# A change to a kernel

A Trainium2 kernel in Tile. Each change is traced through the code before it is run; then its result is given, and at the end why.

## The inputs

From the reference program:

~~~python
D_MODEL = 2048
BATCH = 1
SEQ = 256
DEPTH = 2
N_MIXERS = 2
HEAD_DIM = 128
EPS = 1e-6
FOX_HEADS = D_MODEL // HEAD_DIM
FOX_BLOCK = 128
DIL_PATTERNS = ((128, 1), (512, 4), (2048, 16))
N_GROUPS = len(DIL_PATTERNS)
DIL_SPAN = 128
DIL_HEADS = D_MODEL // (2 * HEAD_DIM)
DIL_V_DIM = D_MODEL // DIL_HEADS
ALIBI_MAX_EXP = 8.0
D_FF = 4 * D_MODEL
N_FOX_LAYERS = (DEPTH + 1) // 2
N_DIL_LAYERS = DEPTH // 2
kernel_name = "fox_dilated_hybrid_trunk"
_drawn_inputs = setup_inputs
def setup_inputs(seed: int = 0) -> dict:
    key = jax.random.key(seed)
    ks = jax.random.split(key, 16)
    D = D_MODEL
    nrm = lambda k, shape, fan_in: jax.random.normal(k, shape, jnp.float32) * fan_in ** -0.5
    x = jax.random.normal(ks[0], (BATCH, SEQ, D), jnp.float32)
    fox_qkv = nrm(ks[1], (N_FOX_LAYERS, D, 3 * FOX_HEADS * HEAD_DIM), D)
    fox_fg = 0.1 * nrm(ks[2], (N_FOX_LAYERS, D, FOX_HEADS), D)
    fox_w_in = jnp.concatenate([fox_qkv, fox_fg], axis=-1)
    fox_b_f = 3.0 + 0.1 * jax.random.normal(ks[3], (N_FOX_LAYERS, FOX_HEADS), jnp.float32)
    fox_q_gain = 1.0 + 0.02 * jax.random.normal(ks[4], (N_FOX_LAYERS, HEAD_DIM), jnp.float32)
    fox_k_gain = 1.0 + 0.02 * jax.random.normal(ks[5], (N_FOX_LAYERS, HEAD_DIM), jnp.float32)
    fox_w_out = nrm(ks[6], (N_FOX_LAYERS, FOX_HEADS * HEAD_DIM, D), FOX_HEADS * HEAD_DIM)
    dil_cols = 2 * N_GROUPS * DIL_HEADS * HEAD_DIM + DIL_HEADS * DIL_V_DIM
    dil_w_in = nrm(ks[7], (N_DIL_LAYERS, D, dil_cols), D)
    dil_q_gain = 1.0 + 0.02 * jax.random.normal(ks[8], (N_DIL_LAYERS, N_GROUPS, HEAD_DIM), jnp.float32)
    dil_k_gain = 1.0 + 0.02 * jax.random.normal(ks[9], (N_DIL_LAYERS, N_GROUPS, HEAD_DIM), jnp.float32)
    dil_w_out = nrm(ks[10], (N_DIL_LAYERS, DIL_HEADS * DIL_V_DIM, D), DIL_HEADS * DIL_V_DIM)
    mix_norm_g = 1.0 + 0.02 * jax.random.normal(ks[11], (DEPTH, D), jnp.float32)
    mlp_norm_g = 1.0 + 0.02 * jax.random.normal(ks[12], (DEPTH, D), jnp.float32)
    mlp_w_up = nrm(ks[13], (DEPTH, D, D_FF), D)
    mlp_w_down = nrm(ks[14], (DEPTH, D_FF, D), D_FF)
    return {"x": x, "fox_w_in": fox_w_in, "fox_b_f": fox_b_f, "fox_q_gain": fox_q_gain,
            "fox_k_gain": fox_k_gain, "fox_w_out": fox_w_out, "dil_w_in": dil_w_in,
            "dil_q_gain": dil_q_gain, "dil_k_gain": dil_k_gain, "dil_w_out": dil_w_out,
            "mix_norm_g": mix_norm_g, "mlp_norm_g": mlp_norm_g,
            "mlp_w_up": mlp_w_up, "mlp_w_down": mlp_w_down}
def setup_inputs(seed=0):
    import zlib
    import numpy as np
    out = dict(_drawn_inputs(seed))
    spreads = {}
    factors = {'fox_b_f': 23.272,
     'fox_q_gain': 8.0,
     'fox_k_gain': 8.0,
     'dil_q_gain': 8.0,
     'dil_k_gain': 8.0,
     'mix_norm_g': 4.687}
    for name, (base, spread) in spreads.items():
        noise = np.random.default_rng([zlib.crc32(name.encode()), seed]).standard_normal(out[name].shape)
        drawn = base * np.exp(spread * noise) if base else spread * noise
        out[name] = __import__('jax').numpy.asarray(drawn.astype(out[name].dtype))
    for name, factor in factors.items():
        out[name] = (out[name] * factor).astype(out[name].dtype)
    return out
~~~

## The kernel

This version passes the check below. Parts that the changes do not touch are left out, as marked.

~~~python
import math
from contextlib import ExitStack
import concourse.bass as bass
import concourse.tile as tile
from concourse import mybir
from concourse.masks import make_identity
from concourse._compat import with_exitstack
F32 = mybir.dt.float32
F32R = mybir.dt.float32r
I32 = mybir.dt.int32
AF = mybir.ActivationFunctionType
ALU = mybir.AluOpType
AX = mybir.AxisListType
PSUM = bass.MemoryType.PSUM
P = 128
D = 2048
S = 256
NT = S // P
NC = 512
NX = D // NC
KC = D // P
DFF = 4 * D
FH = 16
DH = 8
EPS = 1e-6
BIG = 1e30
SCALE = 128.0 ** -0.5
DILATION = (1, 4, 16)
SPAN = 128
N_SLOPES = 3 * DH
RAW_BUFS = 5
W_BUFS = 5
W_SUB = 2
RAW_SUB = 2
PARTS = ((0, 12), (12, 16))
OUT_PARTS = ((0, 12), (12, 14), (14, 16))
S_BUFS = 5
class Jobs:
    def __init__(self):
        self.now = 0
        self.live = []
        self.done = set()
        self.running = False
        self.each_step = None
    def spawn(self, gen):
        self.live.append([self.now, None, gen])
        if not self.running:
            self._run()
    def _run(self):
# ... lines 50 to 63 left out
        self.running = False
    def tick(self):
        self.now += 1
        self._run()
        self.each_step()
    def need(self, key):
        tries = 0
        while key not in self.done:
            self.tick()
            tries += 1
            assert tries < 10000, key
@with_exitstack
def trunk(ctx: ExitStack, tc, x, fox_w_in, fox_b_f, fox_q_gain, fox_k_gain, fox_w_out, dil_w_in,
          dil_q_gain, dil_k_gain, dil_w_out, mix_norm_g, mlp_norm_g, mlp_w_up, mlp_w_down, out):
    nc = tc.nc
    jobs = Jobs()
    pinned = {}
    def clear(steps):
        return steps + (jobs.now + steps + 1) % 2
    def pin():
        traced = nc.cur_bb.bb.instructions
        at = len(traced)
        while at and traced[at - 1] is not pinned["last"]:
            at -= 1
        for i in traced[at:]:
            before = pinned.get(i.engine)
            if before is not None:
                tc.add_manual_dep(
# ... lines 92 to 96 left out
    const = ctx.enter_context(tc.tile_pool(name="const", bufs=1))
    act = ctx.enter_context(tc.tile_pool(name="act", bufs=1))
    wpool = ctx.enter_context(tc.tile_pool(name="wpool", bufs=1))
    work = ctx.enter_context(tc.tile_pool(name="work", bufs=1))
    small = ctx.enter_context(tc.tile_pool(name="small", bufs=8))
    dram = ctx.enter_context(tc.tile_pool(name="dram", bufs=1, space=bass.MemoryType.DRAM))
    ps_acc = ctx.enter_context(tc.tile_pool(name="ps_acc", bufs=4, space=PSUM))
    ps_tp = ctx.enter_context(tc.tile_pool(name="ps_tp", bufs=2, space=PSUM))
    ps_sc = ctx.enter_context(tc.tile_pool(name="ps_sc", bufs=2, space=PSUM))
    warm = small.tile([P, 1], F32, tag="warm", name="warm", bufs=1)
    pinned["last"] = nc.gpsimd.memset(warm, 0.0).ins
    jobs.each_step = pin
    ident = const.tile([P, P], F32, name="ident")
    make_identity(nc, ident)
    mhalf = const.tile([P, 8], F32, name="mhalf")
    nc.gpsimd.memset(mhalf, -0.5)
    spare = ps_acc.tile([P, NC], F32, tag="acc", name="spare")
    zeros = work.tile([P, NC], F32R, tag="w", name="zeros", bufs=6)
    nc.vector.memset(zeros.bitcast(F32), 0.0)
    def wake(times):
        for _ in range(times):
            nc.tensor.matmul(spare, zeros[:, 0:P], zeros, start=True, stop=True)
    wake(6)
    gain = const.tile([P, 4 * KC + 8], F32, name="gain")
    MLP_G, FOX_G, DIL_G = 2 * KC, 4 * KC, 4 * KC + 2
    def gain_rows(name, sources):
        rows = work.tile([2 * KC, P], F32, tag="s", name=name, bufs=S_BUFS)
        at = 0
        for src in sources:
            nc.sync.dma_start(rows[at:at + src.shape[0], :], src)
            at += src.shape[0]
        return rows[0:at, :]
    def gain_columns(name, rows, at):
        n = rows.shape[0]
        ps = ps_tp.tile([P, 512], F32, tag="tp", name=f"ps_{name}")
        nc.tensor.transpose(ps[:, :n], rows, ident[:n, :n])
        nc.vector.tensor_copy(gain[:, at:at + n], ps[:, :n])
    per_chunk = "l (c p) -> (l c) p"
    xt = [act.tile([P, NT, NC], F32, tag=f"x{n}", name=f"x{n}") for n in range(NX)]
    xv = x[0].rearrange("(t p) d -> p t d", p=P)
    bf = const.tile([P, FH], F32, name="bf")
    wfs = work.tile([P, KC, 2 * FH], F32R, tag="t1", name="wfs")
    tables = {}
    def distances():
        di = work.tile([P, 3 * P], I32, tag="s", name="di", bufs=S_BUFS)
        nc.gpsimd.iota(di[:, 0:P], pattern=[[-1, P]], base=0, channel_multiplier=1)
        nc.gpsimd.iota(di[:, P:3 * P], pattern=[[-1, 2 * P]], base=P, channel_multiplier=1)
        return di
    def more_constants():
        yield 5
        wf = work.tile([P, KC, FH], F32, tag="t2", name="wf")
        nc.sync.dma_start(wf, fox_w_in[0][:, 3 * D:3 * D + FH].rearrange("(c p) n -> p c n", p=P))
        nc.sync.dma_start(bf, fox_b_f.to_broadcast([P, FH]))
        qk_rows = gain_rows("g_qk", [fox_q_gain, fox_k_gain, dil_q_gain[0], dil_k_gain[0]])
        mlp_rows = gain_rows("g_mlp", [mlp_norm_g.rearrange(per_chunk, p=P)])
        di = distances()
        yield 9
        nc.scalar.copy(wfs[:, :, 0:FH], wf)
        nc.vector.tensor_sub(wfs[:, :, FH:2 * FH], wf, wfs[:, :, 0:FH].bitcast(F32))
        jobs.done.add("wf")
        yield 1
        gain_columns("g_qk", qk_rows, FOX_G)
        for c in (FOX_G, DIL_G, DIL_G + 1, DIL_G + 2):
            nc.vector.tensor_scalar_mul(gain[:, c:c + 1], gain[:, c:c + 1], SCALE)
        yield 1
        gain_columns("g_mlp", mlp_rows, MLP_G)
        yield 1
        mask = work.tile([P, 3 * P], F32, tag="t0", name="mask")
        nc.vector.tensor_copy(mask, di)
        nc.vector.tensor_scalar(mask, mask, 0.0, None, ALU.is_ge)
        nc.vector.tensor_scalar(mask, mask, BIG, -BIG, ALU.mult, ALU.add)
        tables["mask"] = mask
        jobs.done.add("mask")
    def dilation_tables():
        yield 40
        di = distances()
        yield 4
        df = work.tile([P, 3 * P], F32, tag="s", name="df", bufs=S_BUFS)
        nc.vector.tensor_copy(df, di)
        for g, r in enumerate(DILATION):
            t = work.tile([P, 3 * P], F32, tag=f"t{g}", name=f"dist{g}")
            ok = work.tile([P, 3 * P], F32, tag="s", name=f"ok{g}", bufs=S_BUFS)
            nc.vector.tensor_scalar(ok, df, 0.0, None, ALU.is_ge)
            nc.vector.tensor_scalar(t, df, float(SPAN * r), None, ALU.is_le)
            nc.vector.tensor_mul(ok, ok, t)
            yield 4
            if r > 1:
                ri = work.tile([P, 3 * P], I32, tag="s", name=f"ri{g}", bufs=S_BUFS)
                nc.vector.tensor_scalar(ri, di, r - 1, None, ALU.bitwise_and)
                nc.vector.tensor_copy(t, ri)
                nc.vector.tensor_scalar(t, t, 0.0, None, ALU.is_equal)
                nc.vector.tensor_mul(ok, ok, t)
                yield 4
            nc.vector.tensor_mul(t, df, ok)
            nc.vector.tensor_scalar(ok, ok, -BIG, BIG, ALU.mult, ALU.add)
            nc.vector.tensor_add(t, t, ok)
            tables[g] = t
            jobs.done.add(("table", g))
            yield 4
    plan = []
    def add(w, rows, cols):
        for r in range(rows[0], rows[1], RAW_SUB * P):
            plan.append((w, r, cols))
    def add_group(*chunks, parts=PARTS):
        for a, b in parts:
            for w, cols in chunks:
                add(w, (a * P, b * P), cols)
    def add_out(w):
        add_group(*((w, [(n * NC, NC)]) for n in range(3)), parts=OUT_PARTS)
        for n in range(3, NX):
            add(w, (0, D), [(n * NC, NC)])
# ... lines 208 to 211 left out
    def add_mlp(l):
        for b in range(4):
            if b == 0:
                add_group(*((mlp_w_up[l], [(n * NC, NC)]) for n in range(2)))
            for n in range(0 if b else 2, 4):
                add(mlp_w_up[l], (0, D), [(b * D + n * NC, NC)])
            down = mlp_w_down[l][b * D:(b + 1) * D]
            add_group(*((down, [(n * NC, NC)]) for n in range(2)))
            for n in range(2, NX):
                add(down, (0, D), [(n * NC, NC)])
    add_mlp(0)
    for q4 in range(4):
        heads = [[(c, 2 * P), (3 * DH * P + c, 2 * P)] for c in (g * DH * P + q4 * 2 * P for g in range(3))]
        value = [(6 * DH * P + q4 * NC, NC)]
        if q4 == 0:
            add_group((dil_w_in[0], value), (dil_w_in[0], heads[0]))
        for cols in heads[1:] if q4 == 0 else heads + [value]:
# ... lines 229 to 232 left out
    def move(dst, src):
        nc.sync.dma_start(dst, src)
    def hold(whole):
        if "paced" in issued:
            nc.gpsimd.memset(whole, 0.0)
    state = {"raw": 0, "split": 0}
    raws, splits = [], []
    def load():
        i = state["raw"]
        if i >= len(plan):
            return
        w, r, cols = plan[i]
        t = wpool.tile([P, RAW_SUB, NC], F32, tag="raw", name=f"raw{i}", bufs=RAW_BUFS)
        at = 0
        for c, width in cols:
            src = w[r:r + RAW_SUB * P, c:c + width].rearrange("(c p) n -> p c n", p=P)
            hold(t)
            nc.sync.dma_start(t[:, :, at:at + width], src)
            at += width
        raws.append(t)
        state["raw"] += 1
    def split(parts=(slice(0, W_SUB),)):
        i = state["split"]
        if i >= len(plan):
            return
        hi = wpool.tile([P, W_SUB, NC], F32R, tag="wh", name=f"wh{i}", bufs=W_BUFS)
        lo = wpool.tile([P, W_SUB, NC], F32R, tag="wl", name=f"wl{i}", bufs=W_BUFS)
        splits.append((hi, lo))
        state["split"] += 1
        for part in parts:
            split_part(i, part)
        if parts:
            next_load()
    def split_part(i, part):
        raw, (hi, lo) = raws[i], splits[i]
        nc.scalar.copy(hi[:, part, :], raw[:, part, :])
        nc.vector.tensor_sub(lo[:, part, :], raw[:, part, :], hi[:, part, :].bitcast(F32))
    def next_load():
        if state["raw"] == state["split"] + RAW_BUFS - 1:
            load()
    def in_turn(w, apart=NC // 2):
        return w.rearrange("p (b h n) -> p b n h", n=apart, h=2)
    def by_column(acc, apart=NC // 2):
        return acc.rearrange("p (b n h) -> p b h n", n=apart, h=2)
    def halves(t, apart=NC // 2):
        return t.rearrange("p (b h n) -> p b h n", n=apart, h=2)
    used = [0]
    def sums(pool=ps_acc, tag="acc"):
        return [pool.tile([P, NC], F32, tag=tag, name=f"acc{used[0]}_{t}") for t in range(NT)]
    def product_steps(acc, keys, lhs, steps):
        for k in steps:
            jobs.need(keys(k))
            i = k % W_SUB
            hi, lo = (in_turn(w[:, i, :]) for w in splits[used[0]])
            ah, al = lhs(k)
            for t in range(NT):
                tok = slice(t * P, (t + 1) * P)
                first, last = k == 0, k == KC - 1
                nc.tensor.matmul(acc[t], ah[:, tok], hi, start=first, stop=False)
                nc.tensor.matmul(acc[t], ah[:, tok], lo, start=False, stop=False)
                nc.tensor.matmul(acc[t], al[:, tok], hi, start=False, stop=last)
            if i == W_SUB - 1:
                used[0] += 1
                if "opening" not in issued:
                    split()
            jobs.tick()
    def product(keys, lhs, post):
        acc = sums()
        product_steps(acc, keys, lhs, range(KC))
        jobs.spawn(post(acc))
    def in_group(new, steps, posts, parts=PARTS):
        banks = []
        for a, b in parts:
            for n, post in enumerate(posts):
                if a == 0:
                    banks.append(new(n))
                steps(banks[n], range(a, b))
                if b == KC:
                    jobs.spawn(post(banks[n]))
    def last_product(keys, lhs, ready):
        parts = [(0, slice(0, NC)), (1, slice(0, S)), (1, slice(S, NC))]
        acc = sums() + [ps_tp.tile([P, NC], F32, tag="tp", name="last")]
# ... lines 315 to 335 left out
    hT = {}
    rstd = {}
    def norm_begin(tag):
        rstd[tag] = small.tile([P, NT], F32, tag="rstd", name=f"rstd_{tag}", bufs=2)
        hT[tag] = [None] * (KC // 2)
        return small.tile([P, NT, NX], F32, tag="ssp", name=f"ssp_{tag}", bufs=2)
    def transposed_by_dma(tag, col, n):
        tiles = []
        for t in range(NT):
            if tag != "n2" and n == 2:
                if t == 0:
                    both = work.tile([P, 3, 3 * P], F32, tag="sd", name=f"turned_{tag}_{n}", bufs=1)
                tile_ = both.rearrange("p a b -> p (a b)")[:, t * NC:(t + 1) * NC]
            else:
                tile_ = work.tile([P, NC], F32, tag="w", name=f"turned_{tag}_{n}_{t}", bufs=6)
            blocks = dram.tile([4, 32, 4, P], F32, tag="blocks", name=f"blocks_{tag}_{n}_{t}", bufs=4)
# ... lines 352 to 358 left out
        for tile_, blocks in tiles:
            move(tile_, blocks.rearrange("j c i x -> (j c) (i x)"))
        yield 11 if n else 9
        for half in range(2):
            pr = n * 2 + half
            both = act.tile([P, 2, 2, S], F32R, tag="hT", name=f"hT_{tag}_{pr}", bufs=KC // 2)
            for i in range(2):
                gc = gain[:, col + pr * 2 + i:col + pr * 2 + i + 1]
                for t in range(NT):
                    src = tiles[t][0].rearrange("p (i b r) -> p b i r", i=4, b=4)[:, half * 2 + i]
                    hi, lo = (both[:, i, x, t * P:(t + 1) * P].rearrange("p (i r) -> p i r", i=4) for x in range(2))
                    nc.scalar.activation(hi, src, AF.Copy, scale=gc)
                    nc.vector.scalar_tensor_tensor(lo, src, gc, hi.bitcast(F32), ALU.mult, ALU.subtract)
            hT[tag][pr] = both
            jobs.done.add((tag, pr))
            yield 1
    def norm_chain(tag, col, n, ssp, wait, later):
        yield wait
        if tag != "n0":
            yield from transposed_by_dma(tag, col, n)
        else:
            for half in range(2):
                pr = n * 2 + half
                both = act.tile([P, 2, 2, S], F32R, tag="hT", name=f"hT_{tag}_{pr}", bufs=KC // 2)
                for i, (pool, of) in enumerate(((ps_tp, "tp"), (ps_sc, "sc"))):
                    pt = pool.tile([P, S], F32, tag=of, name=f"ptx_{tag}_{pr}_{i}")
                    c = (half * 2 + i) * P
                    for t in range(NT):
                        nc.tensor.transpose(pt[:, t * P:(t + 1) * P], xt[n][:, t, c:c + P], ident)
                    gc = gain[:, col + pr * 2 + i:col + pr * 2 + i + 1]
                    nc.scalar.activation(both[:, i, 0, :], pt, AF.Copy, scale=gc)
                    nc.vector.scalar_tensor_tensor(both[:, i, 1, :], pt, gc, both[:, i, 0, :].bitcast(F32),
                                                   ALU.mult, ALU.subtract)
                hT[tag][pr] = both
                jobs.done.add((tag, pr))
                yield 1 if n < 2 else 2
        yield later
        for t in range(NT):
            junk = work.tile([P, NC], F32, tag="vw", name=f"junk_{tag}_{n}_{t}", bufs=1)
            nc.scalar.activation(junk, xt[n][:, t, :], AF.Square, accum_out=ssp[:, t, n:n + 1])
        jobs.done.add((tag, "n", n))
        if n == NX - 1:
            for m in range(NX):
                yield (tag, "n", m)
            ms = small.tile([P, NT], F32, tag="ms", name=f"ms_{tag}", bufs=2)
            rstd[tag, 2] = small.tile([P, NT], F32, tag="rstd2", name=f"rstd2_{tag}", bufs=2)
            nc.vector.tensor_reduce(ms, ssp, AX.X, ALU.add)
            nc.vector.tensor_scalar(ms, ms, 1.0 / D, EPS, ALU.mult, ALU.add)
            nc.gpsimd.tensor_tensor(rstd[tag], ms, mhalf[:, :NT], ALU.pow)
            nc.vector.tensor_mul(rstd[tag, 2], rstd[tag], rstd[tag])
            jobs.done.add((tag, "rstd"))
    def lhs_h(tag):
        def get(k):
            both = hT[tag][k // 2]
            return both[:, k % 2, 0, :], both[:, k % 2, 1, :]
        return get
    def keys_h(tag):
        return lambda k: (tag, k // 2)
    def qk_chain(acc, tag, key, parts):
        yield (tag, "rstd")
        sq = []
        for t in range(NT):
            s = work.tile([P, NC], F32, tag="w", name=f"sq_{key}_{t}", bufs=6)
            nc.scalar.activation(halves(s), by_column(acc[t]), AF.Square, scale=rstd[tag][:, t:t + 1])
            sq.append(s)
        ss = small.tile([P, NT, 4], F32, tag="ss", name=f"ss_{key}")
        for t in range(NT):
            nc.vector.tensor_reduce(ss[:, t, :], sq[t].rearrange("p (h d) -> p h d", h=4), AX.X, ALU.add)
        nc.vector.tensor_scalar(ss, ss, 1.0 / P, EPS, ALU.mult, ALU.add)
        rq = small.tile([P, NT, 4], F32, tag="rq", name=f"rq_{key}")
        nc.gpsimd.tensor_tensor(rq, ss, mhalf.rearrange("p (t h) -> p t h", t=NT), ALU.pow)
        yield 4
        qn, turns = [], []
        for t in range(NT):
            nc.vector.tensor_scalar_mul(rq[:, t, :], rq[:, t, :], rstd[tag][:, t:t + 1])
            q = work.tile([P, 4, P], F32, tag="w", name=f"qn_{key}_{t}", bufs=6)
            nc.vector.tensor_mul(q.rearrange("p (h g) d -> p h g d", h=2),
                                 acc[t].rearrange("p (g d h) -> p h g d", h=2, g=2),
                                 rq[:, t, :].rearrange("p (h g) -> p h g", h=2).unsqueeze(3).to_broadcast([P, 2, 2, P]))
            turned = sq[t].rearrange("p (j h r) -> p j h r", j=4, h=4)
            nc.vector.transpose(turned.rearrange("p j h r -> p h j r"), q.rearrange("p h (j c) -> p h j c", c=32))
            blocks = dram.tile([4, 32, 4, P], F32, tag="blocks", name=f"blocks_{key}_{t}", bufs=4)
            for i in range(4):
                move(blocks[:, :, i, :].rearrange("j c x -> c j x"), sq[t][32 * i:32 * i + 32].rearrange("p (j x) -> p j x", j=4))
            qn.append(q)
            turns.append(blocks)
            yield 2
        yield 1
        for t in range(NT):
            yield 2 * t
            move(qn[t], turns[t].rearrange("j c i x -> (j c) (i x)").rearrange("p (h d) -> p h d", h=4))
        yield clear(6)
        for t in range(NT):
            subs = []
            for n, (c, nh, gcol, (whole, hi, lo)) in enumerate(parts):
                keys = hi.shape[2] == S
                src = qn[t].rearrange("p i (h r) -> p h i r", h=4)[:, c // P:c // P + nh]
                to = sq[0].rearrange("p (n i x) -> p n i x", n=2, i=2)[:, n] if t else whole
                nc.scalar.activation(to.rearrange("p h (i r) -> p h i r", i=4), src, AF.Copy, scale=gain[:, gcol:gcol + 1])
                if t == 0 and not keys:
                    continue
                at = slice(t * P, (t + 1) * P) if keys else slice(0, P)
                a, b = (x[:, :, at].rearrange("p i (h n) -> p i h n", h=2) for x in (hi, lo))
                of = to.rearrange("p i (n h) -> p i h n" if keys else "p i (h n) -> p i h n", h=2)
                nc.scalar.copy(a, of)
                subs.append((b, of, a))
            yield 2
            for b, of, a in subs:
                nc.vector.tensor_sub(b, of, a.bitcast(F32))
        jobs.done.add(key)
    def v_chain(acc, tag, key, dst):
        yield (tag, "rstd")
        whole, v_hi, v_lo = dst
        by_rstd = [rstd[tag][:, t:t + 1] for t in range(NT)]
        nc.scalar.activation(halves(v_hi), by_column(acc[0]), AF.Copy, scale=by_rstd[0])
        nc.scalar.activation(halves(whole), by_column(acc[1]), AF.Copy, scale=by_rstd[1])
        yield 1
        nc.vector.scalar_tensor_tensor(halves(v_lo), by_column(acc[0]), by_rstd[0], halves(v_hi).bitcast(F32),
                                       ALU.mult, ALU.subtract)
        jobs.done.add(key)
    oT = {}
    def by_token(po):
        return po[:, 0:S].rearrange("p (n b) -> p b n", b=2)
    def pv(pt_sb, vt, cols, o_hi, o_lo, name, apart):
        for i, c in enumerate(cols):
            if i:
                yield 1
            po = ps_sc.tile([P, 512], F32, tag="sc", name=f"po_{name}_{i}")
# ... lines 487 to 495 left out
    def p_turned(p, name, landing):
        turned = work.tile([P, 4, 3, 32], F32, tag="s", name=f"turned_{name}", bufs=S_BUFS)
        nc.vector.transpose(turned.rearrange("p j b r -> p b j r"), p.rearrange("p (b j c) -> p b j c", b=3, c=32))
        blocks = dram.tile([4, 32, 4, 3 * 32], F32, tag="pblocks", name=f"pblocks_{name}", bufs=4)
        for i in range(4):
            move(blocks[:, :, i, :].rearrange("j c x -> c j x"),
                 turned[32 * i:32 * i + 32].rearrange("p j b r -> p j (b r)"))
        yield 5
        move(turned.rearrange("p i b r -> p (i b r)"), blocks.rearrange("j c i x -> (j c) (i x)"))
        yield clear(landing)
        return turned
    def p_split(turned, name):
        p_hi, p_lo = (work.tile([P, S], F32R, tag=f"pT{x}", name=f"pT{x}_{name}", bufs=1) for x in "hl")
        first = turned.rearrange("p i b r -> p b i r")[:, 0:2]
        hi, lo = (x.rearrange("p (b i r) -> p b i r", b=2, i=4) for x in (p_hi, p_lo))
        nc.scalar.copy(hi, first)
        yield 2
        nc.vector.tensor_sub(lo, first, hi.bitcast(F32))
        return p_hi, p_lo, turned[:, :, 2, :]
    def heads_pair(name, slot, keys):
        whole = work.tile([P, 2, P], F32, tag=f"qkw{slot}", name=f"{name}w", bufs=1)
        hi, lo = (work.tile([P, 2, S if keys else P], F32R, tag=f"{'k' if keys else 'q'}{x}{slot}",
                            name=f"{name}{x}", bufs=1) for x in "hl")
        return whole, hi, lo
    def values(name):
        whole = work.tile([P, NC], F32, tag="vw", name=f"{name}w", bufs=1)
        v_hi, v_lo = (work.tile([P, NC], F32R, tag=f"v{x}", name=f"{name}{x}", bufs=1) for x in "hl")
        return whole, v_hi, v_lo
    def scores(ps, t, q, k, i):
        (q_whole, q_hi, q_lo), (k_whole, k_hi, k_lo) = q, k
        if t == 0:
            nc.tensor.matmul(ps[:, 0:P], q_whole[:, i, :], k_whole[:, i, :], start=True, stop=True)
            return
        for x, (a, b) in enumerate(((q_hi, k_hi), (q_hi, k_lo), (q_lo, k_hi))):
            nc.tensor.matmul(ps[:, P:3 * P], a[:, i, :], in_turn(b[:, i, :], P // 2), start=x == 0, stop=x == 2)
    c_q = const.tile([P, NT, FH], F32, name="c_q")
    negc = dram.tile([FH, 3 * P], F32, tag="negc", name="negc", bufs=1)
    def gate(tag):
        pf = ps_sc.tile([2 * FH, 2 * S], F32, tag="sc", name="pf")
        for k in range(KC):
            both = hT[tag][k // 2][:, k % 2]
            nc.tensor.matmul(pf, wfs[:, k, :], both.rearrange("p x s -> p (x s)"), start=k == 0, stop=k == KC - 1)
        jobs.spawn(gate_chain(tag, pf))
    def gate_chain(tag, pf):
        yield (tag, "rstd")
        tri = work.tile([P, P], F32, tag="s", name="tri", bufs=S_BUFS)
# ... lines 542 to 544 left out
        ones = work.tile([P, P], F32, tag="s", name="ones", bufs=S_BUFS)
        nc.gpsimd.memset(ones, 1.0)
        f = work.tile([2 * FH, S], F32, tag="s", name="g_f", bufs=S_BUFS)
# ... lines 548 to 550 left out
        pft = ps_sc.tile([P, NT, 2 * FH], F32, tag="sc", name="pft")
        for t in range(NT):
            nc.tensor.transpose(pft[:, t, :], f[:, t * P:(t + 1) * P], ident[:2 * FH, :2 * FH])
        z = small.tile([P, NT, FH], F32, tag="g_z", name="g_z", bufs=1)
# ... lines 555 to 558 left out
        neg = small.tile([P, NT, FH], F32, tag="g_n", name="g_n", bufs=1)
        nc.vector.tensor_scalar(neg, z, -1.0, None, ALU.mult)
        nc.vector.tensor_tensor(neg, neg, z, ALU.min)
        e = small.tile([P, NT, FH], F32, tag="g_e", name="g_e", bufs=1)
        nc.scalar.activation(e, neg, AF.Exp)
        yield 1
        u = small.tile([P, NT, FH], F32, tag="g_u", name="g_u", bufs=1)
# ... lines 566 to 568 left out
        u2 = small.tile([P, NT, FH], F32, tag="g_u2", name="g_u2", bufs=1)
        nc.vector.tensor_mul(u2, u, u)
        s = small.tile([P, NT, FH], F32, tag="g_s", name="g_s", bufs=1)
        nc.vector.tensor_scalar(s, u2, 1.0 / 19.0, None, ALU.mult)
        for odd in (17, 15, 13, 11, 9, 7, 5, 3):
# ... lines 574 to 576 left out
        lf = small.tile([P, NT, FH], F32, tag="g_lf", name="g_lf", bufs=1)
        nc.vector.scalar_tensor_tensor(lf, s, -2.0, z, ALU.mult, ALU.add)
        yield 10
        pc = ps_sc.tile([P, NT, FH], F32, tag="sc", name="pc")
# ... lines 581 to 585 left out
        pct = ps_sc.tile([FH, S], F32, tag="sc", name="pct")
        for t in range(NT):
            nc.tensor.transpose(pct[:, t * P:(t + 1) * P], c_q[:, t, :], ident)
        ct = work.tile([FH, 3 * P], F32, tag="s", name="g_ct", bufs=S_BUFS)
# ... lines 590 to 593 left out
    def fox_head(j, hh, qT, kT, vt):
        h = 4 * j + hh
        at = ((2, 7, 12, 16) if j == 3 else (3, 8, 18, 22))[hh]
# ... lines 597 to 602 left out
        bias = work.tile([P, 3 * P], F32, tag="bias", name=f"bias{h}", bufs=2)
# ... lines 604 to 610 left out
        ps = ps_sc.tile([P, 512], F32, tag="sc", name=f"sc_f{h}")
        for t in range(NT):
            scores(ps, t, qT[hh // 2], kT[hh // 2], hh % 2)
        s = work.tile([P, 3 * P], F32, tag="s", name=f"s_f{h}", bufs=S_BUFS)
        nm = small.tile([P, NT], F32, tag="nm", name=f"nm_f{h}")
        den = small.tile([P, NT], F32, tag="den", name=f"den_f{h}")
# ... lines 617 to 630 left out
        turned = yield from p_turned(s, f"f{h}", 5 if j == 3 else 6)
# ... lines 632 to 634 left out
        if ("f", j) not in oT:
            oT["f", j] = tuple(
                act.tile([P, 4, S], F32R, tag=f"aT{x}", name=f"oTf{x}_{h}", bufs=KC // 4) for x in "hl")
        hi, lo = oT["f", j]
        yield from pv(pt_sb, vt, [hh * P], [hi[:, hh, :]], [lo[:, hh, :]], f"f{h}", int(j < 3))
        jobs.done.add(("of", h))
    def dil_head(q4, i, qTs, kTs, vt):
# ... lines 642 to 645 left out
        s = work.tile([P, 3, 3 * P], F32, tag="sd", name=f"sd{h}", bufs=1)
        for g in range(3):
            yield ("table", g)
            ps = ps_sc.tile([P, 512], F32, tag="sc", name=f"sc_d{h}_{g}")
# ... lines 650 to 655 left out
        nm = small.tile([P, NT], F32, tag="nm", name=f"nm_d{h}")
        den = small.tile([P, NT], F32, tag="den", name=f"den_d{h}")
# ... lines 658 to 666 left out
        p = work.tile([P, 3 * P], F32, tag="s", name=f"p_d{h}", bufs=S_BUFS)
# ... lines 668 to 671 left out
        turned = yield from p_turned(p, f"d{h}", 6 if q4 == 3 else 10)
# ... lines 673 to 675 left out
        if ("d", q4) not in oT:
            oT["d", q4] = tuple(
                act.tile([P, 4, S], F32R, tag=f"aT{x}", name=f"oTd{x}_{h}", bufs=KC // 4) for x in "hl")
        hi, lo = (x[:, 2 * i:2 * i + 2] for x in oT["d", q4])
        yield from pv(pt_sb, vt, [i * S, i * S + P], [hi[:, 0, :], hi[:, 1, :]], [lo[:, 0, :], lo[:, 1, :]], f"d{h}", int(q4 < 3))
        jobs.done.add(("od", h))
    def dilated(tag):
        for q4 in range(4):
            qTs = [heads_pair(f"dqT{q4}_{g}", g, False) for g in range(3)]
            kTs = [heads_pair(f"dkT{q4}_{g}", 3 + g, True) for g in range(3)]
            vt = values(f"dv{q4}")
            def heads_post(g):
                return lambda acc: qk_chain(acc, tag, ("dqk", q4, g),
                                            [(0, 2, DIL_G + g, qTs[g]), (2 * P, 2, DIL_G + 3 + g, kTs[g])])
            def value_post(acc):
                return v_chain(acc, tag, ("dv", q4), vt)
            if q4 == 0:
                in_group(lambda n: sums(), lambda acc, ks: product_steps(acc, keys_h(tag), lhs_h(tag), ks),
                         [value_post, heads_post(0)])
            for g in range(1 if q4 == 0 else 0, 3):
                product(keys_h(tag), lhs_h(tag), heads_post(g))
            for i in range(2):
                jobs.spawn(dil_head(q4, i, qTs, kTs, vt))
            if q4:
                product(keys_h(tag), lhs_h(tag), value_post)
    def add_chain(acc, n, then, ready, scale):
        yield scale and (scale, "rstd") or 0
        for t in range(NT):
# ... lines 704 to 713 left out
    def final_add(n, tag):
        def ready(acc, t, cols):
            at = halves(xt[n][:, t, :])[:, 0, :, cols.start // 2:cols.stop // 2]
            sums = acc.rearrange("p (n h) -> p h n", h=2)
            nc.vector.scalar_tensor_tensor(at, sums, rstd[tag, 2][:, t:t + 1], at, ALU.mult, ALU.add)
            dst = out[0][t * P:(t + 1) * P, n * NC:(n + 1) * NC].rearrange("p (h n) -> p h n", h=2)
            (nc.scalar if cols.start else nc.sync).dma_start(dst[:, :, cols.start // 2:cols.stop // 2], at)
        return ready
    def out_proj(keys, lhs, then=None, ready=None, scale=None, group=0, parts=OUT_PARTS):
        posts = [lambda acc, n=n: add_chain(acc, n, then, ready, scale) for n in range(NX)]
        if group:
            in_group(lambda n: sums(*(() if n < 2 else (ps_tp, "tp"))),
                     lambda acc, ks: product_steps(acc, keys, lhs, ks), posts[0:group], parts)
        for n in range(group, NX):
            if ready is not None and n == NX - 1:
                last_product(keys, lhs, final_add(n, scale))
            else:
                product(keys, lhs, posts[n])
    def store(n, t):
        nc.sync.dma_start(out[0][t * P:(t + 1) * P, n * NC:(n + 1) * NC], xt[n][:, t, :])
    def up_chain(acc, key, n, aT):
        yield clear(0)
        tiles = []
        for t in range(NT):
            a = work.tile([P, NC], F32, tag="w", name=f"a_{key}_{n}_{t}", bufs=6)
            nc.scalar.activation(halves(a), by_column(acc[t]), AF.Relu)
            nc.scalar.activation(a, a, AF.Square)
            yield 1
            tile_ = work.tile([P, NC], F32, tag="w", name=f"turned_{key}_{n}_{t}", bufs=6)
            blocks = dram.tile([4, 32, 4, P], F32, tag="blocks", name=f"blocks_{key}_{n}_{t}", bufs=4)
            nc.vector.transpose(tile_.rearrange("p (j b r) -> p b j r", j=4, b=4),
                                a.rearrange("p (b j c) -> p b j c", j=4, c=32))
            for i in range(4):
                move(blocks[:, :, i, :].rearrange("j c x -> c j x"),
                     tile_[32 * i:32 * i + 32].rearrange("p (j x) -> p j x", j=4))
            tiles.append((tile_, blocks))
            yield 1
        for tile_, blocks in tiles:
            yield 2
            move(tile_, blocks.rearrange("j c i x -> (j c) (i x)"))
        yield clear(6)
        hi, lo = (act.tile([P, 4, S], F32R, tag=f"aT{x}", name=f"aT{x}_{key}_{n}", bufs=KC // 4) for x in "hl")
        for t in range(NT):
            src = tiles[t][0].rearrange("p (i b r) -> p b i r", i=4, b=4)
            ah, al = (x[:, :, t * P:(t + 1) * P].rearrange("p b (i r) -> p b i r", i=4) for x in (hi, lo))
            nc.scalar.copy(ah, src)
            yield 1
            nc.vector.tensor_sub(al, src, ah.bitcast(F32))
            yield 1
        aT[n] = (hi, lo)
        jobs.done.add((key, n))
    def mlp(tag, **after):
        for b in range(4):
            key = f"{tag}a{b}"
            aT = {}
            posts = [lambda acc, n=n: up_chain(acc, key, n, aT) for n in range(4)]
            if b == 0:
                in_group(lambda n: sums(), lambda acc, ks: product_steps(acc, keys_h(tag), lhs_h(tag), ks), posts[0:2])
            for n in range(0 if b else 2, 4):
                product(keys_h(tag), lhs_h(tag), posts[n])
            out_proj(lambda k: (key, k // 4),
                     lambda k: (aT[k // 4][0][:, k % 4, :], aT[k // 4][1][:, k % 4, :]),
                     scale=tag, group=2, parts=PARTS, **(after if b == 3 else {}))
    def normed(tag, col, wait=lambda n: 2, later=lambda n: 2):
        ssp = norm_begin(tag)
        return lambda n: norm_chain(tag, col, n, ssp, wait(n), later(n))
    first = normed("n0", 0, lambda n: (0, 3, 5, 9)[n], lambda n: (13, 12, 9, 7)[n])
    first_raw = wpool.tile([P, RAW_SUB, NC], F32, tag="raw", name="raw0", bufs=RAW_BUFS)
    first_w = plan[0][0][0:RAW_SUB * P, 0:NC].rearrange("(c p) n -> p c n", p=P)
    nc.scalar.dma_start(first_raw[:, 0, :], first_w[:, 0, :])
    nc.scalar.activation(warm, warm, AF.Exp)
    def load_x(n, lo=0, hi=NC):
        hold(xt[n])
        nc.sync.dma_start(xt[n][:, :, lo:hi], xv[:, :, n * NC + lo:n * NC + hi])
# ... lines 788 to 796 left out
    for what in (lambda: load_x(1), load, load, lambda: load_x(2), load):
# ... lines 798 to 816 left out
        for _ in range(5):
# ... lines 818 to 826 left out
    jobs.spawn(opening())
    jobs.spawn(more_constants())
    tag = "n0"
    for j in range(4):
        qT = [heads_pair(f"fqT{j}_{i}", i, False) for i in range(2)]
        kT = [heads_pair(f"fkT{j}_{i}", 3 + i, True) for i in range(2)]
        vt = values(f"fv{j}")
        product(keys_h(tag), lhs_h(tag), lambda acc: qk_chain(
            acc, tag, ("fq", j), [(0, 2, FOX_G, qT[0]), (2 * P, 2, FOX_G, qT[1])]))
        if j == 0:
            jobs.need("wf")
# ... lines 838 to 855 left out
_INS = ["x", "fox_w_in", "fox_b_f", "fox_q_gain", "fox_k_gain", "fox_w_out", "dil_w_in", "dil_q_gain",
        "dil_k_gain", "dil_w_out", "mix_norm_g", "mlp_norm_g", "mlp_w_up", "mlp_w_down"]
_OUTS = [((1, 256, 2048), "float32")]
def kernel(**inputs):
# ... lines 860 to 866 left out
    for name in _INS:
        a = _np.ascontiguousarray(inputs[name])
        arrays[f"in_{name}_dram"] = a
        args.append(nc.dram_tensor(f"in_{name}_dram", a.shape, _mybir.dt.from_np(a.dtype), kind="ExternalInput").ap())
    for i, (shape, dtype) in enumerate(_OUTS):
        dt = _mybir.dt.from_np(_np.dtype(dtype))
        args.append(nc.dram_tensor(f"out_{i}_dram", shape, dt, kind="ExternalOutput").ap())
# ... lines 874 to 879 left out
~~~

## The check

Each version is built for the chip and then run in the instruction-level simulator with its race detector on. The run must end, and the outputs must be finite and agree with the reference within bounds. A version can fail by a data race, a semaphore race, a deadlock, NaN or inf, wrong values, a read of memory that it has not written, or a refusal by the build. The simulator fills memory that was never written with NaN and refuses most reads of bytes that still belong to an earlier tile. Tile gives a tile its slot at its first write; tiles of one tag take their slots in the order in which the code first writes them, while other ready work may be reordered; a deadlock over slots is found when the kernel is built.

## Change 1, to the kernel above

~~~diff
--- before.py
+++ after.py
@@ -35,6 +35,11 @@
 PARTS = ((0, 12), (12, 16))
 OUT_PARTS = ((0, 12), (12, 14), (14, 16))
 S_BUFS = 5
+DOWN_PARTS = ((0, 8), (8, 16))
+HC = NC // 2
+SEVEN = ((0, 0, 0, 4), (1, 1, 2, 5), (2, 1, 3, 3), (3, 0, 7, 7), (0, 1, 4, 0), (1, 0, 6, 2), (2, 0, 5, 1))
+SUM_TAGS = ("kh3", "kl3", "kh4", "kl4", "kh5", "kl5", "q0", "q1", "q2", "qkw0", "qkw1", "qkw2", "vh", "vl", "pT", "t1")
+BETWEEN = tuple(range(4, 20, 2)) + tuple(27 + 16 * i // 7 for i in range(8))
 class Jobs:
     def __init__(self):
         self.now = 0
@@ -168,7 +173,7 @@
         tables["mask"] = mask
         jobs.done.add("mask")
     def dilation_tables():
-        yield 40
+        yield ("n1", "halves")
         di = distances()
         yield 4
         df = work.tile([P, 3 * P], F32, tag="s", name="df", bufs=S_BUFS)
@@ -194,9 +199,16 @@
             jobs.done.add(("table", g))
             yield 4
     plan = []
+    units = []
+    woven = {"count": 0, "due": {}, "do": None}
     def add(w, rows, cols):
         for r in range(rows[0], rows[1], RAW_SUB * P):
+            units.append((len(plan), "rows"))
             plan.append((w, r, cols))
+            for at in woven["due"].get(woven["count"], ()):
+                units.extend(((len(plan), "quarters" if at[1] else "first quarters"), (len(plan), "sums")))
+                plan.append(at)
+            woven["count"] += 1
     def add_group(*chunks, parts=PARTS):
         for a, b in parts:
             for w, cols in chunks:
@@ -209,16 +221,24 @@
         for part in range(3):
             add(fox_w_in[0], (0, D), [(part * D + j * NC, NC)])
     add_out(fox_w_out[0])
+    def in_halves():
+        for b in range(1, 4):
+            for i, at in enumerate(BETWEEN):
+                yield 48 * b - 16 + at, b, 2 * (i // 8), i % 8
     def add_mlp(l):
+        woven["count"] = 0
+        for at, b, n, pr in in_halves():
+            woven["due"].setdefault(at, []).append((mlp_w_up[l], pr * RAW_SUB * P, [(b * D + n * NC, NC)]))
         for b in range(4):
             if b == 0:
                 add_group(*((mlp_w_up[l], [(n * NC, NC)]) for n in range(2)))
-            for n in range(0 if b else 2, 4):
+            for n in (1, 3) if b else (2, 3):
                 add(mlp_w_up[l], (0, D), [(b * D + n * NC, NC)])
             down = mlp_w_down[l][b * D:(b + 1) * D]
-            add_group(*((down, [(n * NC, NC)]) for n in range(2)))
+            add_group(*((down, [(n * NC, NC)]) for n in range(2)), parts=DOWN_PARTS)
             for n in range(2, NX):
                 add(down, (0, D), [(n * NC, NC)])
+        woven["due"] = {}
     add_mlp(0)
     for q4 in range(4):
         heads = [[(c, 2 * P), (3 * DH * P + c, 2 * P)] for c in (g * DH * P + q4 * 2 * P for g in range(3))]
@@ -253,7 +273,7 @@
         state["raw"] += 1
     def split(parts=(slice(0, W_SUB),)):
         i = state["split"]
-        if i >= len(plan):
+        if i >= len(units):
             return
         hi = wpool.tile([P, W_SUB, NC], F32R, tag="wh", name=f"wh{i}", bufs=W_BUFS)
         lo = wpool.tile([P, W_SUB, NC], F32R, tag="wl", name=f"wl{i}", bufs=W_BUFS)
@@ -264,11 +284,29 @@
         if parts:
             next_load()
     def split_part(i, part):
-        raw, (hi, lo) = raws[i], splits[i]
+        n, of = units[i]
+        raw, (hi, lo) = raws[n], splits[i]
+        if of == "sums":
+            raw = quarters.pop()
         nc.scalar.copy(hi[:, part, :], raw[:, part, :])
+        if of == "first quarters":
+            nc.gpsimd.memset(hi[:, 0, HC:NC].bitcast(F32), 0.0)
+        if "quarters" in of:
+            sum_quarters(n, raw)
         nc.vector.tensor_sub(lo[:, part, :], raw[:, part, :], hi[:, part, :].bitcast(F32))
+    quarters = []
+    def sum_quarters(n, raw):
+        t = work.tile([P, 2, NC], F32, tag="sd", name=f"quarters{n}", bufs=1)
+        a, b, c, d = (t[:, q // 2, HC * (q % 2):HC * (q % 2) + HC] for q in range(4))
+        nc.vector.tensor_sub(t[:, 0, :].rearrange("p (q n) -> p q n", q=2), raw[:, :, HC:NC],
+                             raw[:, 0, :].rearrange("p (q n) -> p q n", q=2))
+        nc.vector.tensor_sub(c, raw[:, 1, HC:NC], a)
+        nc.vector.tensor_sub(d, raw[:, 1, 0:HC], c)
+        quarters.append(t)
     def next_load():
-        if state["raw"] == state["split"] + RAW_BUFS - 1:
+        n = units[state["split"] - 1][0]
+        whole = state["split"] == len(units) or units[state["split"]][0] != n
+        if whole and state["raw"] == n + RAW_BUFS:
             load()
     def in_turn(w, apart=NC // 2):
         return w.rearrange("p (b h n) -> p b n h", n=apart, h=2)
@@ -296,6 +334,10 @@
                 if "opening" not in issued:
                     split()
             jobs.tick()
+            if i == W_SUB - 1 and woven["do"]:
+                for what in woven["due"].get(woven["count"], ()):
+                    woven["do"](*what)
+                woven["count"] += 1
     def product(keys, lhs, post):
         acc = sums()
         product_steps(acc, keys, lhs, range(KC))
@@ -372,6 +414,35 @@
             hT[tag][pr] = both
             jobs.done.add((tag, pr))
             yield 1
+        if tag in ("n1", "n3"):
+            yield from token_sums(tag, col, n, [tile_.rearrange("p (i b r) -> p b i r", i=4, b=4) for tile_, _ in tiles])
+    def token_sums(tag, col, n, turned):
+        for half in range(2):
+            pr = 2 * n + half
+            (a11, a12), (a21, a22) = ([turned[t][:, 2 * half + i] for i in range(2)] for t in range(NT))
+            even, odd = (gain[:, col + 2 * pr + i:col + 2 * pr + i + 1] for i in range(2))
+            nc.vector.tensor_scalar_mul(a21, a21, even)
+            stt = nc.vector.scalar_tensor_tensor
+            stt(a21, a22, odd, a21, ALU.mult, ALU.add)
+            stt(a11, a11, even, a21, ALU.mult, ALU.subtract)
+            stt(a22, a22, odd, a11, ALU.mult, ALU.add)
+            stt(a12, a12, odd, a11, ALU.mult, ALU.add)
+            yield 1
+        yield clear(0)
+        for half in range(2):
+            pr = 2 * n + half
+            sumT[tag, pr] = [work.tile([P, 4, P], F32R, tag=SUM_TAGS[2 * pr + x], name=f"sums_{tag}_{pr}_{x}", bufs=1)
+                             for x in range(2)]
+            parts = [tuple(x[:, 2 - 2 * t:4 - 2 * t].rearrange("p s (i r) -> p s i r", i=4) for x in sumT[tag, pr])
+                     for t in range(NT)]
+            for t in range(NT):
+                nc.scalar.copy(parts[t][0], turned[t][:, 2 * half:2 * half + 2])
+            yield 1
+            for t in range(NT):
+                nc.vector.tensor_sub(parts[t][1], turned[t][:, 2 * half:2 * half + 2], parts[t][0].bitcast(F32))
+            jobs.done.add(("sums", tag, pr))
+            yield 1
+    sumT = {}
     def norm_chain(tag, col, n, ssp, wait, later):
         yield wait
         if tag != "n0":
@@ -505,18 +576,19 @@
         yield clear(landing)
         return turned
     def p_split(turned, name):
-        p_hi, p_lo = (work.tile([P, S], F32R, tag=f"pT{x}", name=f"pT{x}_{name}", bufs=1) for x in "hl")
+        both = work.tile([P, 2, S], F32R, tag="pT", name=f"pT_{name}", bufs=1)
+        p_hi, p_lo = both[:, 0], both[:, 1]
         first = turned.rearrange("p i b r -> p b i r")[:, 0:2]
         hi, lo = (x.rearrange("p (b i r) -> p b i r", b=2, i=4) for x in (p_hi, p_lo))
         nc.scalar.copy(hi, first)
         yield 2
         nc.vector.tensor_sub(lo, first, hi.bitcast(F32))
         return p_hi, p_lo, turned[:, :, 2, :]
-    def heads_pair(name, slot, keys):
-        whole = work.tile([P, 2, P], F32, tag=f"qkw{slot}", name=f"{name}w", bufs=1)
-        hi, lo = (work.tile([P, 2, S if keys else P], F32R, tag=f"{'k' if keys else 'q'}{x}{slot}",
-                            name=f"{name}{x}", bufs=1) for x in "hl")
-        return whole, hi, lo
+    def heads_pairs(name, slot):
+        whole = work.tile([P, 2, 2, P], F32, tag=f"qkw{slot}", name=f"{name}w", bufs=1)
+        q = work.tile([P, 2, 2, P], F32R, tag=f"q{slot}", name=f"{name}q", bufs=1)
+        k = [work.tile([P, 2, S], F32R, tag=f"k{x}{slot + 3}", name=f"{name}k{x}", bufs=1) for x in "hl"]
+        return (whole[:, 0], q[:, 0], q[:, 1]), (whole[:, 1], *k)
     def values(name):
         whole = work.tile([P, NC], F32, tag="vw", name=f"{name}w", bufs=1)
         v_hi, v_lo = (work.tile([P, NC], F32R, tag=f"v{x}", name=f"{name}{x}", bufs=1) for x in "hl")
@@ -681,8 +753,7 @@
         jobs.done.add(("od", h))
     def dilated(tag):
         for q4 in range(4):
-            qTs = [heads_pair(f"dqT{q4}_{g}", g, False) for g in range(3)]
-            kTs = [heads_pair(f"dkT{q4}_{g}", 3 + g, True) for g in range(3)]
+            qTs, kTs = zip(*(heads_pairs(f"d{q4}_{g}", g) for g in range(3)))
             vt = values(f"dv{q4}")
             def heads_post(g):
                 return lambda acc: qk_chain(acc, tag, ("dqk", q4, g),
@@ -733,11 +804,16 @@
         nc.sync.dma_start(out[0][t * P:(t + 1) * P, n * NC:(n + 1) * NC], xt[n][:, t, :])
     def up_chain(acc, key, n, aT):
         yield clear(0)
-        tiles = []
-        for t in range(NT):
+        def squared(t):
             a = work.tile([P, NC], F32, tag="w", name=f"a_{key}_{n}_{t}", bufs=6)
             nc.scalar.activation(halves(a), by_column(acc[t]), AF.Relu)
             nc.scalar.activation(a, a, AF.Square)
+            return a
+        yield from turn_up(squared, key, n, aT)
+    def turn_up(squared, key, n, aT, free=None):
+        tiles = []
+        for t in range(NT):
+            a = squared(t)
             yield 1
             tile_ = work.tile([P, NC], F32, tag="w", name=f"turned_{key}_{n}_{t}", bufs=6)
             blocks = dram.tile([4, 32, 4, P], F32, tag="blocks", name=f"blocks_{key}_{n}_{t}", bufs=4)
@@ -752,6 +828,9 @@
             yield 2
             move(tile_, blocks.rearrange("j c i x -> (j c) (i x)"))
         yield clear(6)
+        if free:
+            yield free
+            yield clear(0)
         hi, lo = (act.tile([P, 4, S], F32R, tag=f"aT{x}", name=f"aT{x}_{key}_{n}", bufs=KC // 4) for x in "hl")
         for t in range(NT):
             src = tiles[t][0].rearrange("p (i b r) -> p b i r", i=4, b=4)
@@ -762,18 +841,81 @@
             yield 1
         aT[n] = (hi, lo)
         jobs.done.add((key, n))
+    def halves_chain(banks, key, n, aT, free):
+        yield 0
+        c = work.tile([P, NT, NC], F32, tag="sd", name=f"c_{key}_{n}", bufs=1)
+        (c11, c12), (c21, c22) = ([c[:, t, HC * i:HC * i + HC].rearrange("p (h n) -> p h n", h=2) for i in range(2)]
+                                  for t in range(NT))
+        p1, p2, p3, p4, p5, p6, p7 = (by_column(banks[b][:, HC * h:HC * h + HC], HC // 2)[:, 0] for b, h, _, _ in SEVEN)
+        nc.scalar.copy(c11, p1)
+        yield 1
+        nc.vector.tensor_sub(c12, c11, p6)
+        nc.vector.tensor_add(c21, p7, c12)
+        nc.vector.tensor_add(c11, p2, c11)
+        yield 1
+        nc.vector.tensor_add(c22, p5, c21)
+        nc.vector.tensor_add(c12, p5, c12)
+        yield 1
+        nc.vector.tensor_add(c12, p3, c12)
+        nc.vector.tensor_add(c21, p4, c21)
+        yield clear(1)
+        def squared(t):
+            for f in (AF.Relu, AF.Square):
+                nc.scalar.activation(c[:, t, :], c[:, t, :], f)
+            return c[:, t, :]
+        yield from turn_up(squared, key, n, aT, free)
+    def slice_steps(tag, banks, pr):
+        (bh, bl), (th, tl) = splits[used[0]:used[0] + 2]
+        for i, (bank, half, w, a) in enumerate(SEVEN):
+            hi, lo = (in_turn((t if w > 3 else x)[:, w % 4 // 2, HC * (w % 2):HC * (w % 2) + HC], HC // 2)[:, 0]
+                      for x, t in ((bh, th), (bl, tl)))
+            if a < 4:
+                ah, al = (x[:, a, :] for x in sumT[tag, pr])
+            else:
+                ah, al = (hT[tag][pr][:, a % 2, x, (a - 4) // 2 * P:((a - 4) // 2 + 1) * P] for x in range(2))
+            to = banks[bank][:, HC * half:HC * half + HC]
+            if pr == 0 and i < 3:
+                wide = bh.rearrange("p k n -> p (k n)")[:, HC * i:HC * i + NC].rearrange("p (b n) -> p b n", b=2)
+                if i == 2:
+                    wide = bh.rearrange("p k (q n) -> p k q n", q=2)[:, :, 1, :]
+                nc.tensor.matmul(banks[bank], ah, wide.rearrange("p b (h n) -> p b n h", h=2), start=True, stop=False)
+            else:
+                nc.tensor.matmul(to, ah, hi, start=pr == 0 and i == 3, stop=False)
+            nc.tensor.matmul(to, ah, lo, start=False, stop=False)
+            nc.tensor.matmul(to, al, hi, start=False, stop=pr == KC // 2 - 1 and i > 2)
+            if i == 2 or i == 6:
+                used[0] += 1
+                split()
+                jobs.tick()
     def mlp(tag, **after):
+        aTs = [{} for b in range(4)]
+        banks = []
+        def one(b, n, pr):
+            if pr == 0:
+                banks[:] = [pool.tile([P, NC], F32, tag=of, name=f"halves_{tag}_{b}_{n}_{i}")
+                            for pool, of in ((ps_tp, "tp"), (ps_sc, "sc")) for i in range(2)]
+            jobs.need(("sums", tag, pr))
+            slice_steps(tag, banks, pr)
+            if pr == KC // 2 - 1:
+                jobs.spawn(halves_chain(list(banks), f"{tag}a{b}", n, aTs[b], (tag, "down", b - 1)))
+                if (b, n) == (3, 2):
+                    jobs.done.add((tag, "halves"))
+        woven.update(count=0, do=one, due={})
+        for at, *what in in_halves():
+            woven["due"].setdefault(at, []).append(what)
         for b in range(4):
             key = f"{tag}a{b}"
-            aT = {}
-            posts = [lambda acc, n=n: up_chain(acc, key, n, aT) for n in range(4)]
+            aT = aTs[b]
+            posts = [lambda acc, n=n, key=key, aT=aT: up_chain(acc, key, n, aT) for n in range(4)]
             if b == 0:
                 in_group(lambda n: sums(), lambda acc, ks: product_steps(acc, keys_h(tag), lhs_h(tag), ks), posts[0:2])
-            for n in range(0 if b else 2, 4):
+            for n in (1, 3) if b else (2, 3):
                 product(keys_h(tag), lhs_h(tag), posts[n])
             out_proj(lambda k: (key, k // 4),
                      lambda k: (aT[k // 4][0][:, k % 4, :], aT[k // 4][1][:, k % 4, :]),
-                     scale=tag, group=2, parts=PARTS, **(after if b == 3 else {}))
+                     scale=tag, group=2, parts=DOWN_PARTS, **(after if b == 3 else {}))
+            jobs.done.add((tag, "down", b))
+        woven["do"] = None
     def normed(tag, col, wait=lambda n: 2, later=lambda n: 2):
         ssp = norm_begin(tag)
         return lambda n: norm_chain(tag, col, n, ssp, wait(n), later(n))
@@ -828,8 +970,7 @@
     jobs.spawn(more_constants())
     tag = "n0"
     for j in range(4):
-        qT = [heads_pair(f"fqT{j}_{i}", i, False) for i in range(2)]
-        kT = [heads_pair(f"fkT{j}_{i}", 3 + i, True) for i in range(2)]
+        qT, kT = zip(*(heads_pairs(f"f{j}_{i}", i) for i in range(2)))
         vt = values(f"fv{j}")
         product(keys_h(tag), lhs_h(tag), lambda acc: qk_chain(
             acc, tag, ("fq", j), [(0, 2, FOX_G, qT[0]), (2 * P, 2, FOX_G, qT[1])]))
~~~

### Trace

1. The diff in order.
 - New constants: `DOWN_PARTS`, `HC` = 256, `SEVEN`, `SUM_TAGS`, `BETWEEN`.
 - `dilation_tables` waits for `("n1", "halves")`.
 - `units` maps splits to plan entries, and `woven` inserts plan entries at given counts. `add_mlp` drops chunks 0 and 2 for b > 0.
 - `split`, `split_part`, `sum_quarters` and `next_load` use tag `sd` and zero part of `hi`.
 - `product_steps` runs the woven slices.
 - `token_sums` writes `sumT` in the 16 tags of `SUM_TAGS`.
 - `p_split` and `heads_pairs` merge tiles.
 - `up_chain` is factored into `turn_up`.
 - `halves_chain` and `slice_steps` use 2 `tp` banks and 2 `sc` banks.
 - `mlp` drives them all.

2. Space. `qkw0..5` at 1 KiB becomes `qkw0..2` at 2 KiB. Six q tiles at 1 KiB become three at 2 KiB, and `pTh`+`pTl` becomes one 2 KiB `pT`. `sumT` tiles are 4*128*4 = 2 KiB, equal to kh/kl, q, qkw, vh, vl, pT and t1 (16*32*4). `sd` stays at 3*384*4 = 4608 B, above the 4096 B of `quarters` and `c`. There is no growth.

3. Token sums. `a21` becomes A21+A22 = S1. `a11` becomes A11-S1 = -S2. `a22` becomes A22-S2 = A11-A21 = S3. `a12` becomes A12-S2 = S4. `x[:, 2 - 2 * t:4 - 2 * t]` puts t=1 in slots 0,1 (S1, S3) and t=0 in slots 2,3 (-S2, S4). The gains `even` and `odd` are applied once to each quarter, in place, after the `hT` reads of the same tiles; those are tracked dependencies.

4. Weight sums. For q=0: B12-B11 = T1. For q=1: B22-B12 = T3. `c` = B22-T1 = T2, and `d` = B21-T2 = -T4. Indices w 4..7 therefore give T1, T3, T2, -T4.

5. The seven products. (w0,a4) = A11·B11. (w2,a5) = A12·B21. (w3,a3) = S4·B22. (w7,a7) = -A22·T4. (w4,a0) = S1·T1. (w6,a2) = -S2·T2. (w5,a1) = S3·T3. The chain gives c11 = P1+P2. `c12 = c11 - p6` = P1+S2T2 uses c11 before P2 is added, since the lines run in that order. c21 adds P7 and then -P4. c22 adds P5 to c21 before p4 is added. c12 adds P5 and P3. All four match the Winograd form. Each vector operation has one PSUM input.

6. Could a half of a bank carry a stray product? At pr 0 the three wide matmuls have `start=True` over 512 columns. Unit "first quarters" (row 0, so `at[1]` is 0) zeroes `hi[:, 0, HC:NC]`. i=0 sees [B11, 0], i=1 sees flat 256:768 = [0, B21], and i=2 sees the second halves [0, B22]. The unused halves receive zeros with bits set, and i=4, 5, 6 then add with `start=False`. The Trainium skill's PSUM page says a `first_mm` clears bits for the whole bank; here each of banks 0..2 gets just one start, at its first matmul, and bank 3 one at i=3. `lo` for B12 is the full value but no w=1 occurs. `quarters` reads `raw`, which is not zeroed.

7. Column order. Moving data is [n, h] with n=128 per half, in the wide form also per b. `by_column(..., HC // 2)[:, 0]` undoes it to [h, n], and `c` is viewed as (h n). They agree.

8. Order of units against use. `add` appends rows, then the due pair. `product_steps` consumes rows, splits, ticks, then does the due slice. MLP counts: b=0 up 32, down 32; later blocks 16+32. `48 * b - 16` for b=1 is 32, the start of down 0; the n=0 slices are at 36..50, the n=2 slices at 59..75, and the up of b=1 starts at 64. Block 3 ends at 128+43 = 171, before down 3 starts at 176. Both sides share `in_halves`. Inside a slice, `bh` is last read at i=2, where `used` advances; i≥3 reads only `th`. The splits are several ahead, so index `used+1` should exist; the filling is in `opening`, partly left out.

9. `next_load`: for a pair, the load waits for the sums unit, then needs `raw == n + RAW_BUFS`. For plain rows before the first pair n = split-1, which is the old condition. Every plan index loads once, after its own raw is consumed.

10. Slots of `sd` (bufs=1). Could `c` and `quarters` interleave, with pinned engine order making a cycle? `c` is written from spawn T. Its yields 1, 1, 1, `clear(1)` (up to 2), 1, 1, 1 put its last read near T+8, T+9 with a late start. After position 18 the next units are rows 19..27, nine of them, then quarters 27. With five splits ahead, that split comes at row 23's odd k, after nine ticks. The gap after position 43 to the next block's 52 is also nine rows. Jobs run inside the tick, before that split, so it fits narrowly. At spawn no quarters tile is open, because its sums unit was already used.

11. `aT` has four slots. The n=0 halves of block b finish at relative 18 while down b-1 still reads. `yield free` waits for `(tag, "down", b - 1)`, and only then is `aT` written. Down b needs it at relative 48, so there is no cycle. Meanwhile two `w` tiles are held out of six. The up chain of n=1 holds two turned tiles, n=2 two, and n=3 needs up to three at a time as `a0` dies, but n=1's have been read before n=3's chain starts, so six suffice.

12. The `SUM_TAGS` tiles are first written after out_proj's first chunk, by which time all heads are done. `t1` for the dilation tables waits for `("n1", "halves")`, marked before down 3; 64 ticks remain for about 40 of table work. The `tp` and `sc` banks have no other printed user in the MLP before `last_product`, which comes after block 3's halves.

13. Merged tiles. A fox `qkw0` holds q and k parts, both last read by the same heads' `scores`, so release time is unchanged. `hi.shape[2] == S` still distinguishes k (256) from q (128). `pT` has hi and lo read by the same `pv`.

14. Weighing. Algebra, bits, indices and slot lives close on printed lines. The riskiest access is the `quarters` write into `sd` after `c`, closed by the nine-row gap left by `BETWEEN`, with little margin and with `_run` and `pin` partly left out. A slot deadlock there is the main alternative. The forecast is a pass.

Verdict before the run: it passes the check (chance of passing: 77 in 100).

### Result

The version passed the check.

## Why change 1 passed

A near version deadlocked:

~~~text
DeadlockException: Deadlock detected!
Tile quarters196_5433 (needed by I-5434, InstTensorTensor from kernel.py::298) is waiting for a slot of tag 'sd' of pool 'work' (bufs=1); all of that tag's slots are held by c_n1a1_0_5367.
If the tiles on a line above must be live at the same time, raise bufs= for their tag or give some of them another tag.
  line 1006, in kernel: with _tile.TileContext(nc) as tc:
~~~

From that version to this one (the hunks that bear on the fault; 8 others are left out):

~~~diff
--- before.py
+++ after.py
@@ -36,8 +36,9 @@
 OUT_PARTS = ((0, 12), (12, 14), (14, 16))
 S_BUFS = 5
+DOWN_PARTS = ((0, 8), (8, 16))
 HC = NC // 2
-SEVEN = ((0, 0, 0, 4), (0, 1, 2, 5), (2, 1, 3, 3), (3, 0, 7, 7), (1, 1, 4, 0), (1, 0, 6, 1), (2, 0, 5, 2))
+SEVEN = ((0, 0, 0, 4), (1, 1, 2, 5), (2, 1, 3, 3), (3, 0, 7, 7), (0, 1, 4, 0), (1, 0, 6, 2), (2, 0, 5, 1))
 SUM_TAGS = ("kh3", "kl3", "kh4", "kl4", "kh5", "kl5", "q0", "q1", "q2", "qkw0", "qkw1", "qkw2", "vh", "vl", "pT", "t1")
-BETWEEN = tuple(2 + 11 * i // 4 for i in range(16))
+BETWEEN = tuple(range(4, 20, 2)) + tuple(27 + 16 * i // 7 for i in range(8))
 class Jobs:
     def __init__(self):
~~~

The tightest place is tag `sd` with `bufs=1`, shared by `quarters` and `c`. `BETWEEN` spaces them.

After the n=0 slice at position 18 come rows 19 to 27, then quarters. With five splits ahead, that split is issued at row 23's odd k, nine ticks after the spawn. `halves_chain` last reads `c` about eight ticks after it. From 43 to the next block's 52 there are again nine rows.

The near version's `2 + 11 * i // 4` gives 2, 4, 7, 10, 13, 15, 18, 21, then 24, 26. After the slice at 21, the quarters for 24 are already split and summed, so `c` takes the slot. The quarters for 26 are the eighth unit on, and are split at row 24, five ticks after the spawn. The transpose that still reads `c` is issued later. The message names this: `quarters196` waits, `c_n1a1_0` holds. Counting plan entries from 128 (likely, as some plan lines are left out), 196 is exactly that slice. `pin` presumably fixes the engine order that closes the cycle.

The rule comes from the message, the check's text and `pin`: with one slot, where both are on one engine whose order is pinned, the holder's last reader must be issued before the next tile's first write. The other differing hunks were not isolated by a run.

On a chip. No chip run of this version is shown, and a pass in the simulator leaves that open.

The trace in hindsight. The forecast was right. Step 10 decided it: it asked about this pair of tiles and counted nine rows and nine ticks against about eight. Recounting gives the same. It rested on left-out `opening` and `_run` for the five-ahead distance and the resume tick; the near message fits both, and the pass settles the slot doubt. It also settles step 8's "should exist" for `used+1` in this build. Step 10 did not treat the other `sd` users: `s` in `dil_head`, and `both` in `transposed_by_dma`, whose tile `token_sums` now reads later; the pass covers them.

To carry over. When a schedule change interleaves two users of a `bufs=1` tag, count in ticks the holder's last read against the issue of the next user's first write, including how far ahead that write is issued, at every gap and block boundary.
